# A change to a kernel

A Trainium2 kernel in Tile. Each change is traced through the code before it is run; then its result is given, and at the end why.

## The inputs

From the reference program:

~~~python
D_MODEL = 2048
BATCH = 1
SEQ = 256
DEPTH = 1
HEAD_DIM = 64
N_Q_HEADS = 16
N_KV_HEADS = 2
GQA_GROUP = N_Q_HEADS // N_KV_HEADS
ATTN_WIDTH = N_Q_HEADS * HEAD_DIM
KV_WIDTH = N_KV_HEADS * HEAD_DIM
WINDOW = 128
BLOCK = 128
MIX_WIDTH = D_MODEL
CONV_WIDTH = MIX_WIDTH - ATTN_WIDTH
CONV_GROUP_SIZE = 64
N_CONV_GROUPS = CONV_WIDTH // CONV_GROUP_SIZE
CONV_KERNEL = 31
IN_WIDTH = ATTN_WIDTH + 2 * KV_WIDTH + 2 * CONV_WIDTH
D_FF = 5632
LN_EPS = 1e-5
DEEPNORM_ALPHA = (2.0 * DEPTH) ** 0.25
DEEPNORM_BETA = (8.0 * DEPTH) ** -0.25
ATTN_SCALE = 1.0 / math.sqrt(HEAD_DIM)
kernel_name = "hymba_swa_sink_conformer_conv_macaron_deepnorm"
_drawn_inputs = setup_inputs
def setup_inputs(seed: int = 0) -> dict:
    key = jax.random.key(seed)
    ks = jax.random.split(key, 24)
    L = DEPTH
    nrm = lambda k, shape, s: jax.random.normal(k, shape, jnp.float32) * s
    gain = lambda k, n: 1.0 + nrm(k, (L, n), 0.02)
    return {
        "x": nrm(ks[0], (BATCH, SEQ, D_MODEL), 1.0),
        "ffn1_w_gate": nrm(ks[1], (L, D_MODEL, D_FF), D_MODEL ** -0.5),
        "ffn1_w_up": nrm(ks[2], (L, D_MODEL, D_FF), D_MODEL ** -0.5),
        "ffn1_w_down": nrm(ks[3], (L, D_FF, D_MODEL), D_FF ** -0.5 * DEEPNORM_BETA),
        "ln1_g": gain(ks[4], D_MODEL),
        "ln1_b": nrm(ks[5], (L, D_MODEL), 0.02),
        "w_in": nrm(ks[6], (L, D_MODEL, IN_WIDTH), D_MODEL ** -0.5),
        "b_in": nrm(ks[7], (L, IN_WIDTH), 0.02),
        "attn_sinks": nrm(ks[8], (L, N_Q_HEADS), 0.5),
        "conv_dw_w": nrm(ks[9], (L, CONV_KERNEL, CONV_WIDTH), CONV_KERNEL ** -0.5),
        "conv_dw_b": nrm(ks[10], (L, CONV_WIDTH), 0.02),
        "conv_ln_g": gain(ks[11], CONV_WIDTH),
        "conv_ln_b": nrm(ks[12], (L, CONV_WIDTH), 0.02),
        "w_out": nrm(ks[13], (L, MIX_WIDTH, D_MODEL), MIX_WIDTH ** -0.5 * DEEPNORM_BETA),
        "b_out": nrm(ks[14], (L, D_MODEL), 0.02),
        "ln2_g": gain(ks[15], D_MODEL),
        "ln2_b": nrm(ks[16], (L, D_MODEL), 0.02),
        "ffn2_w_gate": nrm(ks[17], (L, D_MODEL, D_FF), D_MODEL ** -0.5),
        "ffn2_w_up": nrm(ks[18], (L, D_MODEL, D_FF), D_MODEL ** -0.5),
        "ffn2_w_down": nrm(ks[19], (L, D_FF, D_MODEL), D_FF ** -0.5 * DEEPNORM_BETA),
        "ln3_g": gain(ks[20], D_MODEL),
        "ln3_b": nrm(ks[21], (L, D_MODEL), 0.02),
    }
def setup_inputs(seed=0):
    import zlib
    import numpy as np
    out = dict(_drawn_inputs(seed))
    spreads = {}
    factors = {'ln1_g': 2.81,
     'b_in': 6.866,
     'attn_sinks': 48.72,
     'conv_dw_b': 6.252,
     'conv_ln_g': 102.507,
     'conv_ln_b': 102.192,
     'b_out': 29.601,
     'ln2_g': 2.712,
     'ln2_b': 2.874,
     'ln3_g': 23.669,
     'ln3_b': 22.844,
     'ln1_b': 5.714}
    for name, (base, spread) in spreads.items():
        noise = np.random.default_rng([zlib.crc32(name.encode()), seed]).standard_normal(out[name].shape)
        drawn = base * np.exp(spread * noise) if base else spread * noise
        out[name] = __import__('jax').numpy.asarray(drawn.astype(out[name].dtype))
    for name, factor in factors.items():
        out[name] = (out[name] * factor).astype(out[name].dtype)
    return out
~~~

## The kernel

This version passes the check below.

~~~python
import math
from contextlib import ExitStack
import concourse.bass as bass
import concourse.tile as tile
from concourse import mybir
from concourse._compat import with_exitstack
from concourse.masks import make_identity
F32 = mybir.dt.float32
F32R = mybir.dt.float32r
BF16 = mybir.dt.bfloat16
I32 = mybir.dt.int32
AF = mybir.ActivationFunctionType
ALU = mybir.AluOpType
AX = mybir.AxisListType
PSUM = bass.MemoryType.PSUM
P = 128
D = 2048
S = 256
DFF = 5632
KT = D // P
JT = DFF // P
JA = 24
JT0 = 2
NC_ = D // 512
HD = 64
NT = 8
CK = 31
ALPHA = 2.0 ** 0.25
SCALE = 1.0 / math.sqrt(HD)
EPS = 1e-5
NEG = -1e30
RSQRT_SEED = float(0x5F3759DF)
RAW_BUFS = 4
RING = 8
LEAD = 7
SKEW = 6
BC = 6
ORDER = "ccqqccqqccqqcc"
CAP = 4.0
CONV_AT = (1, 3, 1)
HB = 5
FINE = 2
POOL_FIRST = (0, 1, 2, 4)
POOL_SPAN = (20, 84)
POOL_SHARE = (4, 7)
ZB = 5
LN_AT = ((5, 0, 0), (5, 0, 1), (6, 1, 0), (6, 2, 0), (6, 1, 1), (6, 3, 0), (6, 0, 2), (6, 2, 1), (7, 3, 1), (7, 0, 2), (7, 0, 2), (8, 0, 2))
ATT = (1, 1, 2, 2, 4, 6, 7)
ENGINES = {getattr(mybir.EngineType, e) for e in ("PE", "DVE", "Activation", "Pool", "SP")}
class Steps:
    def __init__(self, nc, pool, sources, pooled, xT, x_raw, xcat):
        self.nc, self.pool, self.sources, self.pooled = nc, pool, sources, pooled
        self.xT, self.x_raw, self.xcat = xT, x_raw, xcat
        self.loaded = self.open = self.whole = self.done = self.used = self.now = 0
        self.jobs, self.ready = [], {}
        self.later, self.background, self.backlog = [], None, 0.0
    def get_x(self, k0, nk):
        k = slice(k0, k0 + nk)
        self.nc.sync.dma_start(self.x_raw[:, k], self.xT[:, k, :])
        self.jobs.append((None, self.x_raw[:, k], self.xcat[:, k]))
    def get(self, raw, n, at, width):
        src = self.sources[n // 2][:, (n % 2) * 1024 + at : (n % 2) * 1024 + at + width]
        self.nc.sync.dma_start(raw[:, at : at + width], src)
        self.jobs.append((n, raw[:, at : at + width], at))
    def load(self):
        while self.open < RAW_BUFS and self.loaded < 2 * len(self.sources):
            n = self.loaded
            self.loaded += 1
            self.open += 1
            raw = self.pool.tile([P, 1024], F32, tag="raw", name=f"raw{n}", bufs=RAW_BUFS)
            pieces = 2 if n < FINE else 1
            for q in range(pieces):
                if n < KT // 2:
                    self.get_x(2 * n + q, 2 // pieces)
                self.get(raw, n, q * 512, 1024 // pieces)
            self.jobs.append(("free", None, None))
    def split(self):
        nc = self.nc
        n, raw, at = self.jobs.pop(0)
        if n is None:
            nc.scalar.copy(at[:, :, 0, :], raw)
            nc.vector.tensor_tensor(out=at[:, :, 1, :], in0=raw, in1=at[:, :, 0, :].bitcast(F32), op=ALU.subtract)
        else:
            if n not in self.ready:
                self.ready[n] = [
                    self.pool.tile([P, 1024], F32R, tag=t, name=f"{t}{n}", bufs=RING) for t in ("hi", "lo")
                ]
            cols = slice(at, at + raw.shape[1])
            hi, lo = (t[:, cols] for t in self.ready[n])
            nc.scalar.copy(hi, raw)
            eng = nc.gpsimd if n in self.pooled else nc.vector
            eng.tensor_tensor(out=lo, in0=raw, in1=hi.bitcast(F32), op=ALU.subtract)
            if eng is nc.vector:
                self.vector(1.14)
            if cols.stop == 1024:
                self.whole = n + 1
        while self.jobs and self.jobs[0][0] == "free":
            self.jobs.pop(0)
            self.open -= 1
            self.load()
    def ahead(self, most):
        while most > 0 and self.jobs:
            n = self.jobs[0][0]
            if n is not None and n >= min(self.used + LEAD, self.done + RING):
                break
            self.split()
            most -= 1
    def take(self):
        n = self.used
        self.used += 1
        while n >= self.whole:
            self.split()
        return self.ready.pop(n)
    def release(self):
        self.done += 1
    def at(self, delay, work, after=False):
        self.later.append((self.now + delay, after, work))
    def vector(self, us):
        self.backlog += us
    def tensor(self, us):
        self.backlog = max(0.0, self.backlog - us)
    def step(self, us=2.6):
        self.now += 1
        self.tensor(us)
        for after in (False, True):
            due = [x for x in self.later if x[0] <= self.now and x[1] == after]
            self.later = [x for x in self.later if not (x[0] <= self.now and x[1] == after)]
            for x in due:
                x[2]()
            if not after:
                self.ahead(2)
        if self.background is not None:
            self.background()
@with_exitstack
def hybrid_layer(
    ctx: ExitStack, tc: tile.TileContext, xT, x, wt1, wu1, wd1, win, wout, wt2, wu2, wd2,
    rows, ln_cols, b_in, b_tok, sinks, cw, cpar, out,
):
    nc = tc.nc
    const = ctx.enter_context(tc.tile_pool(name="const", bufs=1))
    small = ctx.enter_context(tc.tile_pool(name="small", bufs=4))
    wpool = ctx.enter_context(tc.tile_pool(name="wpool", bufs=1))
    act = ctx.enter_context(tc.tile_pool(name="act", bufs=1))
    psA = ctx.enter_context(tc.tile_pool(name="psA", bufs=2, space=PSUM))
    psB = ctx.enter_context(tc.tile_pool(name="psB", bufs=3, space=PSUM))
    psC = ctx.enter_context(tc.tile_pool(name="psC", bufs=1, space=PSUM))
    xcat = act.tile([P, KT, 2, S], F32R, tag="xcat", name="xcat0")
    sources = []
    def add_ffn(wt, wu, wd):
        sources.extend(wt[q] for q in range(4))
        for j0, j1 in ((0, JA), (JA, JT)):
            for j in range(max(j0, JT0), j1):
                sources.extend((wu[j, 0], wu[j, 1]))
            for c in range(NC_):
                sources.extend(wd[c, g] for g in range(j0 // 4, j1 // 4))
    add_ffn(wt1, wu1, wd1)
    first = 2 * len(sources)
    sources.extend(win[i] for i in range(26))
    for half in (0, 1):
        for c in range(NC_):
            sources.extend(wout[c, 2 * half + g] for g in range(2))
    second = 2 * len(sources)
    add_ffn(wt2, wu2, wd2)
    pooled = {first + i for i in range(*POOL_SPAN) if i * POOL_SHARE[0] % POOL_SHARE[1] < POOL_SHARE[0]}
    for n in (first, second):
        pooled |= {n + i for i in POOL_FIRST}
    xt = act.tile([P, 2, D], F32, tag="xt", name="xt")
    st = Steps(nc, wpool, sources, pooled, xT, xt.rearrange("p b (k n) -> p (b k) n", n=S), xcat)
    st.load()
    ident = const.tile([P, P], F32, name="ident")
    make_identity(nc, ident)
    ident_b = const.tile([P, P], BF16, name="ident_b")
    nc.gpsimd.tensor_copy(ident_b, ident)
    mask = const.tile([P, 3 * P], BF16, name="mask")
    nc.gpsimd.memset(mask, 0.0)
    for lo_, base, mult, step in ((0, 0, 1, -1), (P, -1, -1, 1), (2 * P, 0, 1, -1)):
        nc.gpsimd.affine_select(
            out=mask[:, lo_ : lo_ + P], in_=mask[:, lo_ : lo_ + P], compare_op=ALU.is_ge,
            fill=NEG, base=base, pattern=[[step, P]], channel_multiplier=mult,
        )
    bias = const.tile([P, 26], F32, name="bias")
    cw_sb = const.tile([P, NT, CK], F32, name="cw_sb")
    cp_sb = const.tile([P, 3, NT], F32, name="cp_sb")
    psink = const.tile([P, NT, 2, 2], F32, name="psink")
    nsink = const.tile([P, NT, 2, 2], F32, name="nsink")
    def load_constants():
        nc.sync.dma_start(bias, b_in)
        nc.sync.dma_start(cw_sb, cw)
        nc.sync.dma_start(cp_sb, cpar)
        nc.sync.dma_start(
            psink, sinks.rearrange("t b h -> (t b h)").partition_broadcast(P).rearrange("p (t b h) -> p t b h", t=NT, b=2)
        )
        nc.gpsimd.tensor_scalar(out=nsink, in0=psink, scalar1=-1.0, scalar2=None, op0=ALU.mult)
    def load_tokens(b):
        nc.sync.dma_start(xt[:, b], x[b * P : (b + 1) * P, :])
        st.at(4, lambda: nc.scalar.mul(xt[:, b], xt[:, b], ALPHA))
    def row_chunk(r, c, name):
        t = act.tile([P, 512], F32, tag="bc", name=name, bufs=BC)
        nc.sync.dma_start(t, rows[r, c * 512 : (c + 1) * 512].partition_broadcast(P))
        return t
    def evacuate(ps, b, c, factor, stats):
        y = xt[:, b, c * 512 : (c + 1) * 512]
        nc.vector.scalar_tensor_tensor(out=y, in0=ps, scalar=factor, in1=y, op0=ALU.mult, op1=ALU.add)
        st.vector(0.6)
        if stats is not None:
            nc.vector.bn_stats(out=stats[b][:, c, :], in_=y)
    def new_stats(name):
        return [small.tile([P, NC_, 6], F32, tag=f"st{b}", name=f"{name}{b}", bufs=1) for b in range(2)]
    def rsqrt(var, y, between=()):
        v = small.tile([P, 1], F32, tag="rs_v", name="rs_v")
        w = small.tile([P, 1], F32, tag="rs_w", name="rs_w")
        t = small.tile([P, 1], F32, tag="rs_t", name="rs_t")
        nc.vector.tensor_scalar(out=v, in0=var, scalar1=EPS, scalar2=None, op0=ALU.add)
        nc.vector.tensor_scalar(
            out=y.bitcast(I32), in0=v.bitcast(I32), scalar1=-0.5, scalar2=RSQRT_SEED,
            op0=ALU.mult, op1=ALU.add,
        )
        nc.vector.tensor_scalar(out=w, in0=v, scalar1=-0.5, scalar2=None, op0=ALU.mult)
        for _ in range(3):
            if between:
                between.pop(0)()
            nc.vector.tensor_scalar(out=t, in0=y, scalar1=y, scalar2=w, op0=ALU.mult, op1=ALU.mult)
            nc.vector.tensor_scalar(out=y, in0=t, scalar1=1.5, scalar2=y, op0=ALU.add, op1=ALU.mult)
    waiting = []
    def norm_to_features(b, stats, par, gcol, xc):
        mv, r = par[:, b, 0:2], par[:, b, 2:3]
        zs, tps = [], []
        def turn(c):
            if c % 2 == 0:
                tps.append(psA.tile([P, 2, 4, P], F32, tag="gu", name=f"tp{b}_{c}"))
            tp = tps[c // 2][:, c % 2]
            for k in range(4):
                nc.tensor.transpose(tp[:, k], zs[c][:, k * P : (k + 1) * P], ident)
        def scale(c):
            tp = tps[c // 2][:, c % 2]
            k4, cols = slice(4 * c, 4 * c + 4), slice(b * P, (b + 1) * P)
            full = zs[c].rearrange("p (k n) -> p k n", k=4)
            for k in range(4):
                g, be = (lnp[:, gcol + n, 4 * c + k : 4 * c + k + 1] for n in range(2))
                nc.scalar.activation(full[:, k], tp[:, k], AF.Identity, scale=g, bias=be)
            nc.scalar.copy(xc[:, k4, 0, cols], full)
            waiting.append(lambda: nc.vector.tensor_tensor(
                out=xc[:, k4, 1, cols], in0=full, in1=xc[:, k4, 0, cols].bitcast(F32), op=ALU.subtract
            ))
        def settle(most=9):
            for _ in range(min(most, len(waiting))):
                waiting.pop(0)()
        nc.vector.bn_aggr(out=mv, in_=stats[b].rearrange("p c s -> p (c s)"))
        rsqrt(mv[:, 1:2], r, waiting)
        settle()
        for c in range(NC_):
            z = act.tile([P, 512], F32, tag="z", name=f"z{b}_{c}", bufs=ZB)
            nc.vector.tensor_scalar(
                out=z, in0=xt[:, b, c * 512 : (c + 1) * 512], scalar1=mv[:, 0:1], scalar2=r,
                op0=ALU.subtract, op1=ALU.mult,
            )
            zs.append(z)
        for n, c, what in LN_AT:
            st.at(n, lambda c=c, what=what: (turn(c) if what == 0 else scale(c) if what == 1 else settle(1)))
    def residuals(par, row, more, eng, start, every):
        def scale():
            for b in range(2):
                nc.vector.tensor_scalar(
                    out=par[:, b, 3:4], in0=par[:, b, 2:3], scalar1=ALPHA, scalar2=None, op0=ALU.mult
                )
        st.at(start, scale)
        for c in range(NC_):
            at = start + 1 + c * every
            def get(c=c, at=at):
                g, be = row_chunk(row, c, f"rg{row}_{c}"), row_chunk(row + 1, c, f"rb{row}_{c}")
                bo = row_chunk(more, c, f"ro{row}_{c}") if more is not None else None
                ys = [xt[:, b, c * 512 : (c + 1) * 512] for b in range(2)]
                work = [lambda: nc.scalar.mul(be, be, ALPHA)]
                if more is not None:
                    work.append(lambda: eng.tensor_tensor(out=be, in0=be, in1=bo, op=ALU.add))
                for b in range(2):
                    work.append(lambda b=b: nc.vector.tensor_scalar(
                        out=ys[b], in0=ys[b], scalar1=par[:, b, 0:1], scalar2=par[:, b, 3:4],
                        op0=ALU.subtract, op1=ALU.mult,
                    ))
                    work.append(lambda b=b: eng.tensor_tensor(out=ys[b], in0=ys[b], in1=g, op=ALU.mult))
                    work.append(lambda b=b: eng.tensor_tensor(out=ys[b], in0=ys[b], in1=be, op=ALU.add))
                for n, x_ in enumerate(work):
                    st.at(2 + n, x_, True)
            st.at(at, get, True)
    def norm_to_rows(b, stats, par, gb, store):
        mv, r = par[:, b, 0:2], par[:, b, 2:3]
        nc.vector.bn_aggr(out=mv, in_=stats[b].rearrange("p c s -> p (c s)"))
        def scaled(c):
            y = xt[:, b, c * 512 : (c + 1) * 512]
            nc.vector.scalar_tensor_tensor(
                out=y, in0=y, scalar=mv[:, 0:1], in1=gb[c][0], op0=ALU.subtract, op1=ALU.mult
            )
        scaled(0)
        rsqrt(mv[:, 1:2], r, [lambda c=c: scaled(c) for c in range(1, NC_)])
        for c in range(NC_):
            y = xt[:, b, c * 512 : (c + 1) * 512]
            nc.vector.scalar_tensor_tensor(out=y, in0=y, scalar=r, in1=gb[c][1], op0=ALU.mult, op1=ALU.add)
            store(b, c, y)
    def mm3(ps, s_hi, s_lo, m_hi, m_lo, start, stop):
        nc.tensor.matmul(ps, s_hi, m_hi, start=start, stop=False)
        nc.tensor.matmul(ps, s_hi, m_lo, start=False, stop=False)
        nc.tensor.matmul(ps, s_lo, m_hi, start=False, stop=stop)
    def token_mm(ps, lhs, k0, t, nk, b, w):
        for q in range(2):
            k = 2 * t + q
            at = (slice(None), k0 + k, slice(b * P, (b + 1) * P))
            n = slice(q * 512, (q + 1) * 512)
            mm3(ps, lhs[0][at], lhs[1][at], w[0][:, n], w[1][:, n], k == 0, k == nk - 1)
    def token_group(xc, skew):
        lhs = (xc[:, :, 0, :], xc[:, :, 1, :])
        ps = [psB.tile([P, 512], F32, tag="acc", name=f"grp{b}") for b in range(2)]
        held = []
        for t in range(skew):
            held.append(st.take())
            token_mm(ps[0], lhs, 0, t, KT, 0, held[t])
            st.step()
        for t in range(skew):
            token_mm(ps[1], lhs, 0, t, KT, 1, held[t])
            st.release()
            st.step()
        for t in range(skew, KT // 2):
            w = st.take()
            for b in range(2):
                token_mm(ps[b], lhs, 0, t, KT, b, w)
            st.release()
            st.step()
        return ps
    def tokens_by(lhs, k0, nk, factor, stats, finish):
        half = nk // 2
        order = [(c, t) for c in range(NC_) for t in range(half)]
        skew = SKEW if finish is not None else 0
        held, sums = [], {}
        for n, (c, t) in enumerate(order):
            if t == 0:
                sums[c] = [psB.tile([P, 512], F32, tag="acc", name=f"acc{b}") for b in range(2)]
            w = st.take()
            token_mm(sums[c][0], lhs, k0, t, nk, 0, w)
            if t == half - 1:
                evacuate(sums[c][0], 0, c, factor, stats)
            if n >= len(order) - skew:
                held.append((c, t, w))
            else:
                token_mm(sums[c][1], lhs, k0, t, nk, 1, w)
                st.release()
            if t == half - 1 and not held:
                evacuate(sums[c][1], 1, c, factor, stats)
            if n == len(order) - 1 and skew:
                finish(0)
            st.step()
        for n, (c, t, w) in enumerate(held):
            token_mm(sums[c][1], lhs, k0, t, nk, 1, w)
            st.release()
            if t == half - 1:
                evacuate(sums[c][1], 1, c, factor, stats)
            if n == skew - 1:
                finish(1)
            st.step()
    def ffn(xc, tag, skew, begun, prepare, finish):
        with tc.tile_pool(name=f"ffn{tag}", bufs=2) as pool:
            for part, (j0, j1) in enumerate(((0, JA), (JA, JT))):
                n = j1 - j0
                hh = pool.tile([P, JA, S], F32R, tag="hh", name=f"hh{part}", bufs=1)
                hl = pool.tile([P, JA, S], F32R, tag="hl", name=f"hl{part}", bufs=1)
                if part == 0:
                    ps = token_group(xc, skew)
                    tp = psA.tile([P, 2, 512], F32, tag="gu", name="tph")
                    hts = []
                    def swiglu(ps=ps, hts=hts, pool=pool):
                        for b in range(2):
                            sl = pool.tile([P, S], F32, tag="sl", name="slt")
                            nc.scalar.activation(sl, ps[b][:, :S], AF.Silu)
                            ht = pool.tile([P, S], F32, tag="hf", name="ht")
                            nc.vector.tensor_tensor(out=ht, in0=sl, in1=ps[b][:, S:], op=ALU.mult)
                            hts.append(ht)
                    def turn(tp=tp, hts=hts, hh=hh, hl=hl):
                        for b in range(2):
                            for i in range(JT0):
                                nc.tensor.transpose(
                                    tp[:, i, b * P : (b + 1) * P], hts[b][:, i * P : (i + 1) * P], ident
                                )
                        nc.scalar.copy(hh[:, :JT0], tp[:, :, :S])
                        nc.vector.tensor_tensor(
                            out=hl[:, :JT0], in0=tp[:, :, :S], in1=hh[:, :JT0].bitcast(F32), op=ALU.subtract
                        )
                    swiglu()
                    st.at(2, turn)
                    begun()
                for j in range(JT0 if part == 0 else 0, n):
                    gu = psA.tile([P, 2, 512], F32, tag="gu", name="gu")
                    parts = []
                    for n4 in range(4):
                        m, h = divmod(n4, 2)
                        parts.append(st.take())
                        for q in range(8):
                            k = 8 * h + q
                            nc.tensor.matmul(
                                gu[:, m, :], parts[n4][0][:, q * P : (q + 1) * P],
                                xc[:, k].rearrange("p a n -> p (a n)"), start=k == 0, stop=False,
                            )
                        st.step(1.8)
                    for n4 in range(4):
                        m, h = divmod(n4, 2)
                        for q in range(8):
                            k = 8 * h + q
                            nc.tensor.matmul(
                                gu[:, m, S:], parts[n4][1][:, q * P : (q + 1) * P], xc[:, k, 0, :],
                                start=False, stop=k == KT - 1,
                            )
                        st.release()
                        if n4 == 1:
                            st.step(1.9)
                    corr = pool.tile([P, 2, S], F32, tag="corr", name="corr")
                    both = pool.tile([P, 2, S], F32, tag="both", name="both")
                    sl = pool.tile([P, S], F32, tag="sl", name="sl")
                    hf = pool.tile([P, S], F32, tag="hf", name="hf")
                    def gate(gu=gu, corr=corr, both=both, sl=sl):
                        nc.scalar.copy(corr, gu[:, :, S:])
                        nc.vector.tensor_tensor(out=both, in0=gu[:, :, :S], in1=corr, op=ALU.add)
                    def swish(both=both, sl=sl, hf=hf):
                        nc.scalar.activation(sl, both[:, 0], AF.Silu)
                        nc.vector.tensor_tensor(out=hf, in0=sl, in1=both[:, 1], op=ALU.mult)
                    def split(j=j, hf=hf, hh=hh, hl=hl):
                        nc.scalar.copy(hh[:, j], hf)
                        nc.vector.tensor_tensor(
                            out=hl[:, j], in0=hf, in1=hh[:, j].bitcast(F32), op=ALU.subtract
                        )
                    gate()
                    st.at(1, swish, True)
                    st.at(2, split, True)
                    st.step(1.9)
                if part == 1:
                    prepare(pool)
                stats = new_stats(f"st{tag}") if part == 1 else None
                tokens_by((hh, hl), 0, n, 0.5, stats, (lambda b: finish(b, stats)) if part == 1 else None)
    def params(name):
        return small.tile([P, 2, 4], F32, tag=name, name=name, bufs=1)
    lnp = const.tile([P, 4, KT], F32, name="lnp")
    const.tile([P, 8], F32, name="fill")
    def begun1():
        load_constants()
        nc.sync.dma_start(lnp, ln_cols)
        for b in range(2):
            st.at(8 + 4 * b, lambda b=b: load_tokens(b))
    x1 = act.tile([P, KT, 2, S], F32R, tag="xcat", name="xcat1")
    par1, par2, par3 = params("par1"), params("par2"), params("par3")
    ffn(xcat, "1", 0, begun1, lambda pool: None, lambda b, s: norm_to_features(b, s, par1, 0, x1))
    x2 = mixer(tc, nc, locals())
    rows3 = []
    def prepare3(pool):
        for c in range(NC_):
            g = pool.tile([P, 512], F32, tag=("corr", "both")[c % 2], name=f"g3{c}")
            nc.sync.dma_start(g, rows[5, c * 512 : (c + 1) * 512].partition_broadcast(P))
            rows3.append((g, row_chunk(6, c, f"b3{c}")))
    def store(b, c, y):
        nc.sync.dma_start(out[b * P : (b + 1) * P, c * 512 : (c + 1) * 512], y)
    ffn(
        x2, "2", SKEW, lambda: residuals(par2, 3, None, nc.vector, 4, 6), prepare3,
        lambda b, s: norm_to_rows(b, s, par3, rows3, store),
    )
def mixer(tc, nc, env):
    act, small, psA, psB, st = env["act"], env["small"], env["psA"], env["psB"], env["st"]
    xt, x1, mm3, tokens_by = env["xt"], env["x1"], env["mm3"], env["tokens_by"]
    bias, cw_sb, cp_sb, nsink, psink = (env[k] for k in ("bias", "cw_sb", "cp_sb", "nsink", "psink"))
    ident, ident_b, mask = env["ident"], env["ident_b"], env["mask"]
    blk = [slice(b * P, (b + 1) * P) for b in range(2)]
    with tc.tile_pool(name="mix", bufs=1) as pool:
        mh = pool.tile([P, 2 * NT, S], F32R, name="mh")
        ml = pool.tile([P, 2 * NT, S], F32R, name="ml")
        cv = pool.tile([P, NT, S], F32, name="cv")
        bk = act.tile([P, 512], F32, tag="bc", name="bk", bufs=BC)
        nc.sync.dma_start(bk, env["b_tok"].partition_broadcast(P))
        grp = env["token_group"](x1, SKEW)
        kvq = pool.tile([P, 2, 512], F32, name="kvq")
        kT = pool.tile([P, S], F32, name="kT")
        qTs = {t: pool.tile([P, S], F32, tag="qT", name="qT", bufs=3) for t in range(2)}
        v = [kvq[:, b, P : 2 * P] for b in range(2)]
        for b in range(2):
            nc.vector.tensor_tensor(out=kvq[:, b], in0=grp[b], in1=bk, op=ALU.add)
        def turn_first():
            tq = psA.tile([P, 2, 512], F32, tag="gu", name="tq")
            for b in range(2):
                for n, col in enumerate((0, 2, 3)):
                    nc.tensor.transpose(
                        tq[:, n // 2, (n % 2) * S + b * P : (n % 2) * S + (b + 1) * P],
                        kvq[:, b, col * P : (col + 1) * P], ident,
                    )
            nc.scalar.copy(kT, tq[:, 0, :S])
            nc.scalar.copy(qTs[0], tq[:, 0, S:])
            nc.scalar.copy(qTs[1], tq[:, 1, :S])
            attend(0)
            st.at(3, lambda: attend(1))
        st.at(1, turn_first)
        env["residuals"](env["par1"], 0, 2, nc.gpsimd, 3, 8)
        def features(ps):
            for half in range(2):
                w = st.take()
                for q in range(8):
                    k = 8 * half + q
                    n = slice(q * P, (q + 1) * P)
                    mm3(ps, w[0][:, n], w[1][:, n], x1[:, k, 0, :], x1[:, k, 1, :], k == 0, k == KT - 1)
                st.release()
                if half == 0:
                    st.step()
        hcs = [pool.tile([P, CK - 1 + S], F32, name=f"hc{i}") for i in range(HB)]
        for hc in hcs:
            nc.gpsimd.memset(hc[:, : CK - 1], 0.0)
        chains, todo = [], []
        def taps():
            while st.backlog < CAP:
                if not chains:
                    if len(todo) < 2:
                        return
                    for u in range(2):
                        i, hc = todo.pop(0)
                        acc = (psB.tile([P, 512], F32, tag="acc", name="conv") if u else env["psC"].tile([P, 512], F32, tag="conv", name="conv"))[:, :S]
                        chains.append([lambda k=k, i=i, hc=hc, acc=acc: tap(k, i, hc, acc) for k in range(CK)])
                for chain in chains[:]:
                    chain.pop(0)()
                    st.vector(0.4)
                    if not chain:
                        chains.remove(chain)
        def tap(k, i, hc, acc):
            if k == 0:
                nc.scalar.activation(
                    acc, hc[:, :S], AF.Identity, scale=cw_sb[:, i, 0:1], bias=cp_sb[:, 0, i : i + 1]
                )
            else:
                nc.vector.scalar_tensor_tensor(
                    out=acc if k < CK - 1 else cv[:, i], in0=hc[:, k : k + S], scalar=cw_sb[:, i, k : k + 1],
                    in1=acc, op0=ALU.mult, op1=ALU.add,
                )
        def glu(i, ps):
            hc = hcs[i % HB]
            sg = pool.tile([P, S], F32, tag="sg", name="sg", bufs=2)
            nc.scalar.activation(sg, ps[:, S:], AF.Sigmoid, bias=bias[:, 18 + i : 19 + i])
            nc.vector.scalar_tensor_tensor(
                out=hc[:, CK - 1 :], in0=ps[:, :S], scalar=bias[:, 10 + i : 11 + i], in1=sg,
                op0=ALU.add, op1=ALU.mult,
            )
            st.vector(0.4)
            todo.append((i, hc))
        spans = [slice(0, P), slice(P, 3 * P)]
        def attend(i):
            qT = qTs.pop(i)
            sc = psA.tile([P, 2, 512], F32, tag="gu", name="sc")
            rows = [slice(h * HD, (h + 1) * HD) for h in range(2)]
            for h in range(2):
                nc.tensor.matmul(sc[:, h, : 3 * P], ident_b, mask, start=True, stop=False)
            for h, r in enumerate(rows):
                nc.tensor.matmul(sc[:, h, :P], qT[r, :P], kT[r, :P], start=False, stop=False)
            for h, r in enumerate(rows):
                nc.tensor.matmul(sc[:, h, P : 3 * P], qT[r, P:], kT[r, :], start=False, stop=True)
            mx = small.tile([P, 2, 2], F32, tag="mx", name="mx")
            nm = small.tile([P, 2, 2], F32, tag="nm", name="nm")
            se = small.tile([P, 2, 2], F32, tag="se", name="se")
            sm = small.tile([P, 2, 2], F32, tag="sm", name="sm")
            pr = pool.tile([P, 2, 3 * P], F32, tag="pr", name="pr", bufs=2)
            pT = pool.tile([P, 2, 3 * P], F32, tag="pT", name="pT", bufs=2)
            tps = []
            st.tensor(1.6)
            def most():
                for b in range(2):
                    nc.vector.tensor_reduce(out=mx[:, b], in_=sc[:, :, spans[b]], axis=AX.X, op=ALU.max)
                nc.vector.scalar_tensor_tensor(
                    out=nm, in0=mx, scalar=-SCALE, in1=nsink[:, i], op0=ALU.mult, op1=ALU.min
                )
                nc.vector.tensor_tensor(out=se, in0=psink[:, i], in1=nm, op=ALU.add)
                st.vector(1.5)
            def exps():
                for h in range(2):
                    for b in range(2):
                        nc.scalar.activation(
                            pr[:, h, spans[b]], sc[:, h, spans[b]], AF.Exp, bias=nm[:, b, h : h + 1], scale=SCALE,
                            accum_out=sm[:, b, h : h + 1],
                        )
                nc.scalar.activation(se, se, AF.Exp)
            def shares():
                nc.vector.tensor_tensor(out=sm, in0=sm, in1=se, op=ALU.add)
                nc.vector.reciprocal(sm, sm)
                st.vector(0.3)
            def divide():
                for h in range(2):
                    for b in range(2):
                        nc.scalar.mul(pr[:, h, spans[b]], pr[:, h, spans[b]], sm[:, b, h : h + 1])
            def turn():
                tp = psA.tile([P, 2, 512], F32, tag="gu", name="tp")
                for h in range(2):
                    for n in range(3):
                        nc.tensor.transpose(
                            tp[:, h, n * P : (n + 1) * P], pr[:, h, n * P : (n + 1) * P], ident
                        )
                nc.scalar.copy(pT, tp[:, :, : 3 * P])
                st.tensor(0.7)
                tps.append(tp)
            def values():
                o = tps[0][:, :, 3 * P :]
                st.tensor(0.9)
                rows = [slice(h * HD, (h + 1) * HD) for h in range(2)]
                for n, (ob, vb, start, stop) in enumerate(((0, 0, True, True), (1, 0, True, False), (1, 1, False, True))):
                    for h, r in enumerate(rows):
                        nc.tensor.matmul(o[r, ob], v[vb][:, r], pT[:, h, n * P : (n + 1) * P], start=start, stop=stop)
            def keep():
                o = tps[0][:, :, 3 * P :]
                m = [x_[:, i].rearrange("p (b n) -> p b n", b=2) for x_ in (mh, ml)]
                nc.scalar.copy(m[0], o)
                nc.vector.tensor_tensor(out=m[1], in0=o, in1=m[0].bitcast(F32), op=ALU.subtract)
                st.vector(0.35)
            for n, (work, after) in zip(
                ATT, ((most, False), (exps, True), (shares, False), (divide, True), (turn, False), (values, False), (keep, False))
            ):
                st.at(n, work, after)
        st.background = taps
        nconv, nq = 0, 2
        for kind in ORDER:
            ps = psB.tile([P, 512], F32, tag="acc", name=f"in_{kind}")
            features(ps[:, :S])
            if kind == "c":
                st.step()
                features(ps[:, S:])
                glu(nconv, ps)
                nconv += 1
                st.step()
            else:
                qTs[nq] = pool.tile([P, S], F32, tag="qT", name="qT", bufs=3)
                nc.scalar.activation(qTs[nq], ps[:, :S], AF.Identity, bias=bias[:, nq : nq + 1])
                st.at(2, lambda i=nq: attend(i))
                nq += 1
                st.step()
        while st.later and any(x_[0] - st.now < 12 for x_ in st.later):
            st.step()
        def channel_norm(b):
            tk = psA.tile([P, 2, 512], F32, tag="gu", name="tk")
            cst = small.tile([P, 2, 6], F32, tag="cst", name="cst")
            mv = small.tile([P, 2], F32, tag="mv", name=f"cmv{b}")
            r = small.tile([P, 1], F32, tag="cr", name=f"cr{b}")
            for i in range(NT):
                nc.tensor.transpose(
                    tk[:, i // 4, (i % 4) * P : (i % 4 + 1) * P], cv[:, i, blk[b]], ident
                )
            def normed():
                for c in range(2):
                    nc.vector.bn_stats(out=cst[:, c], in_=tk[:, c])
                nc.vector.bn_aggr(out=mv, in_=cst.rearrange("p c s -> p (c s)"))
                env["rsqrt"](mv[:, 1:2], r)
                for c in range(2):
                    nc.vector.tensor_scalar(
                        out=cv[:, 4 * c : 4 * c + 4, blk[b]], in0=tk[:, c].rearrange("p (i n) -> p i n", i=4),
                        scalar1=mv[:, 0:1], scalar2=r, op0=ALU.subtract, op1=ALU.mult,
                    )
            def swish():
                zt = psA.tile([P, 2, 512], F32, tag="gu", name="zt")
                for i in range(NT):
                    nc.tensor.transpose(zt[:, i // 4, (i % 4) * P : (i % 4 + 1) * P], cv[:, i, blk[b]], ident)
                for c in range(2):
                    sw = act.tile([P, 4, P], F32, tag="z", name="sw", bufs=ZB)
                    for n in range(4):
                        i = 4 * c + n
                        nc.scalar.activation(
                            sw[:, n], zt[:, c, n * P : (n + 1) * P], AF.Silu,
                            bias=cp_sb[:, 2, i : i + 1], scale=cp_sb[:, 1, i : i + 1],
                        )
                    m = [x_[:, NT + 4 * c : NT + 4 * c + 4, blk[b]] for x_ in (mh, ml)]
                    nc.scalar.copy(m[0], sw)
                    nc.vector.tensor_tensor(out=m[1], in0=sw, in1=m[0].bitcast(F32), op=ALU.subtract)
            st.at(CONV_AT[0], normed)
            st.at(CONV_AT[1], swish)
        def conv_end():
            if chains or todo:
                return taps()
            st.background = None
            channel_norm(0)
            st.at(CONV_AT[2], lambda: channel_norm(1))
        st.background = conv_end
        tokens_by((mh, ml), 0, NT, 1.0, None, None)
        while st.background is not None:
            st.step()
        while any(x_[0] - st.now < 8 for x_ in st.later):
            st.step()
        stats = env["new_stats"]("stm")
        x2 = act.tile([P, KT, 2, S], F32R, tag="xcat", name="xcat2")
        tokens_by(
            (mh, ml), NT, NT, 1.0, stats, lambda b: env["norm_to_features"](b, stats, env["par2"], 2, x2)
        )
    return x2
def _layout(inputs):
    import numpy as np
    f = {k: np.asarray(v) for k, v in inputs.items()}
    x = f["x"][0]
    def cols(w, n):
        return w.reshape(KT, P, n, P).transpose(2, 1, 0, 3).reshape(n, P, KT * P)
    def rows_of(w):
        n = w.shape[0] // (4 * P)
        m = w.shape[1] // 512
        return w.reshape(n, 4, P, m, 512).transpose(3, 0, 2, 1, 4).reshape(m, n, P, 2048)
    def up(g, u):
        return np.stack([cols(g, JT), cols(u, JT)], axis=1)
    def up_tok(g, u):
        return rows_of(np.concatenate([g[:, : JT0 * P], u[:, : JT0 * P]], axis=1))[0]
    heads = np.stack([np.arange(NT), np.arange(NT) + NT], axis=1)
    qcols = (heads.reshape(-1)[:, None] * HD + np.arange(HD)).reshape(-1)
    order = np.concatenate([qcols, np.arange(1024, 3328)])
    w_in, b_in = f["w_in"][0][:, order], f["b_in"][0][order]
    win = cols(w_in, 26)
    seq, nc_, nq = [], 0, 2
    for kind in ORDER:
        if kind == "c":
            seq += [10 + nc_, 18 + nc_]
            nc_ += 1
        else:
            seq.append(nq)
            nq += 1
    first = np.concatenate([np.arange(1024, 1280), np.arange(2 * P)])
    w_out = f["w_out"][0]
    w_out = np.concatenate([w_out[qcols], w_out[1024:]], axis=0)
    return {
        "xT": x.T.reshape(KT, P, S).transpose(1, 0, 2),
        "x": x,
        "wt1": up_tok(f["ffn1_w_gate"][0], f["ffn1_w_up"][0]),
        "wu1": up(f["ffn1_w_gate"][0], f["ffn1_w_up"][0]),
        "wd1": rows_of(f["ffn1_w_down"][0]),
        "win": np.concatenate([rows_of(w_in[:, first])[0], win[seq]]),
        "wout": rows_of(w_out),
        "wt2": up_tok(f["ffn2_w_gate"][0], f["ffn2_w_up"][0]),
        "wu2": up(f["ffn2_w_gate"][0], f["ffn2_w_up"][0]),
        "wd2": rows_of(f["ffn2_w_down"][0]),
        "rows": np.stack([f[k][0] for k in ("ln1_g", "ln1_b", "b_out", "ln2_g", "ln2_b", "ln3_g", "ln3_b")]),
        "ln_cols": np.stack(
            [f[k][0].reshape(KT, P).T for k in ("ln1_g", "ln1_b", "ln2_g", "ln2_b")], axis=1
        ),
        "b_in": b_in.reshape(26, P).T,
        "b_tok": b_in[first],
        "sinks": np.stack([f["attn_sinks"][0].reshape(2, NT).T] * 2, axis=1),
        "cw": f["conv_dw_w"][0].T.reshape(NT, P, CK).transpose(1, 0, 2),
        "cpar": np.stack([f[k][0].reshape(NT, P).T for k in ("conv_dw_b", "conv_ln_g", "conv_ln_b")], axis=1),
    }
def kernel(**inputs):
    import numpy as np
    import concourse.bacc as bacc
    from concourse.bass_utils import run_bass_kernel_spmd as run
    nc = bacc.Bacc("TRN2", target_bir_lowering=False, num_devices=1, dynamic_dma_scratch_size=1024)
    arrays, args = {}, []
    for name, a in _layout(inputs).items():
        a = np.ascontiguousarray(a)
        arrays[f"in_{name}"] = a
        args.append(nc.dram_tensor(f"in_{name}", a.shape, mybir.dt.from_np(a.dtype), kind="ExternalInput").ap())
    args.append(nc.dram_tensor("out_0", (S, D), F32, kind="ExternalOutput").ap())
    with tile.TileContext(nc) as tc:
        with tc.manual_schedule(engines=ENGINES):
            hybrid_layer(tc, *args)
    r = run(nc, [arrays], core_ids=[0])
    return r.results[0]["out_0"].reshape(1, S, D)
~~~

## The check

Each version is built for the chip and then run in the instruction-level simulator with its race detector on. The run must end, and the outputs must be finite and agree with the reference within bounds. A version can fail by a data race, a semaphore race, a deadlock, NaN or inf, wrong values, a read of memory that it has not written, or a refusal by the build. The simulator fills memory that was never written with NaN and refuses most reads of bytes that still belong to an earlier tile. Tile gives a tile its slot at its first write; tiles of one tag take their slots in the order in which the code first writes them, while other ready work may be reordered; a deadlock over slots is found when the kernel is built. The race detector takes semaphore waits and drains, with what follows from them, as order. Queue order serves between TensorE's matmuls and transposes, except in the row-tile case below; on another engine it does not order a compute instruction's write after an earlier compute instruction's read, whatever the distance. It also counts as data races, when nothing orders them, two engines on one PSUM bank and 32-partition quadrant, reads included; two matmuls from different row tiles of one tiling mode into one bank and quadrant; and two Pool instructions in which different Q7 cores both read or both write the same 16 partitions, the cores being counted from each operand's start partition. A wait on an engine's compute instruction covers its earlier compute instructions. Most reads of SBUF or PSUM bytes last written under another tensor's name are refused, padding included.

## Change 1, to the kernel above

~~~diff
--- before.py
+++ after.py
@@ -40,11 +40,14 @@
 CONV_AT = (1, 3, 1)
 HB = 5
 FINE = 2
-POOL_FIRST = (0, 1, 2, 4)
+POOL_FIRST = ()
 POOL_SPAN = (20, 84)
 POOL_SHARE = (4, 7)
 ZB = 5
-LN_AT = ((5, 0, 0), (5, 0, 1), (6, 1, 0), (6, 2, 0), (6, 1, 1), (6, 3, 0), (6, 0, 2), (6, 2, 1), (7, 3, 1), (7, 0, 2), (7, 0, 2), (8, 0, 2))
+LN_AT = (
+    {0: "z0 z1 z2 z3", 5: "t0 t1 | s0", 6: "t2 | s1 l0", 7: "t3 l1 | s2", 8: "l2 | s3", 9: "l3"},
+    {0: "z0 z1", 4: "z2 z3", 5: "t0 t1 | s0", 6: "t2 l0 | s1", 7: "t3 l1 | s2", 8: "l2 | s3", 9: "l3"},
+)
 ATT = (1, 1, 2, 2, 4, 6, 7)
 ENGINES = {getattr(mybir.EngineType, e) for e in ("PE", "DVE", "Activation", "Pool", "SP")}
 class Steps:
@@ -221,10 +224,9 @@
                 between.pop(0)()
             nc.vector.tensor_scalar(out=t, in0=y, scalar1=y, scalar2=w, op0=ALU.mult, op1=ALU.mult)
             nc.vector.tensor_scalar(out=y, in0=t, scalar1=1.5, scalar2=y, op0=ALU.add, op1=ALU.mult)
-    waiting = []
     def norm_to_features(b, stats, par, gcol, xc):
         mv, r = par[:, b, 0:2], par[:, b, 2:3]
-        zs, tps = [], []
+        zs, tps = {}, []
         def turn(c):
             if c % 2 == 0:
                 tps.append(psA.tile([P, 2, 4, P], F32, tag="gu", name=f"tp{b}_{c}"))
@@ -239,24 +241,24 @@
                 g, be = (lnp[:, gcol + n, 4 * c + k : 4 * c + k + 1] for n in range(2))
                 nc.scalar.activation(full[:, k], tp[:, k], AF.Identity, scale=g, bias=be)
             nc.scalar.copy(xc[:, k4, 0, cols], full)
-            waiting.append(lambda: nc.vector.tensor_tensor(
+            lows[c] = lambda: nc.vector.tensor_tensor(
                 out=xc[:, k4, 1, cols], in0=full, in1=xc[:, k4, 0, cols].bitcast(F32), op=ALU.subtract
-            ))
-        def settle(most=9):
-            for _ in range(min(most, len(waiting))):
-                waiting.pop(0)()
-        nc.vector.bn_aggr(out=mv, in_=stats[b].rearrange("p c s -> p (c s)"))
-        rsqrt(mv[:, 1:2], r, waiting)
-        settle()
-        for c in range(NC_):
-            z = act.tile([P, 512], F32, tag="z", name=f"z{b}_{c}", bufs=ZB)
+            )
+        def centre(c):
+            zs[c] = act.tile([P, 512], F32, tag="z", name=f"z{b}_{c}", bufs=ZB)
             nc.vector.tensor_scalar(
-                out=z, in0=xt[:, b, c * 512 : (c + 1) * 512], scalar1=mv[:, 0:1], scalar2=r,
+                out=zs[c], in0=xt[:, b, c * 512 : (c + 1) * 512], scalar1=mv[:, 0:1], scalar2=r,
                 op0=ALU.subtract, op1=ALU.mult,
             )
-            zs.append(z)
-        for n, c, what in LN_AT:
-            st.at(n, lambda c=c, what=what: (turn(c) if what == 0 else scale(c) if what == 1 else settle(1)))
+        lows = {}
+        parts = {"z": centre, "t": turn, "s": scale, "l": lambda c: lows[c]()}
+        nc.vector.bn_aggr(out=mv, in_=stats[b].rearrange("p c s -> p (c s)"))
+        rsqrt(mv[:, 1:2], r)
+        for at, plan in LN_AT[b].items():
+            for late, names in enumerate(plan.split("|")):
+                for name in names.split():
+                    work = lambda part=parts[name[0]], c=int(name[1]): part(c)
+                    work() if at == 0 else st.at(at, work, late == 1)
     def residuals(par, row, more, eng, start, every):
         def scale():
             for b in range(2):
~~~

### Trace

**Step 1. The hunks in order.**
- Constants: `POOL_FIRST` becomes `()`, which touches only the set `pooled`. `LN_AT` becomes two dictionaries, one per token block.
- The list `waiting` goes. `zs` becomes a dictionary.
- `scale` stores its low-part subtraction in `lows[c]` instead of queueing it.
- `settle` and the z loop go. `centre(c)` makes one z tile (tag `z`, 5 buffers, 2 KiB per partition). A loop over `LN_AT[b]` runs or delays centre, turn, scale and low. Buffers touched: tag `z`, tag `gu` (psA, two slots of two banks), `xc` (x1 or x2), `par`, `xt`.

**Step 2. Names and parsing.** Is any removed name still used? `waiting` and `settle` were used only inside `norm_to_features`. `rsqrt(mv[:, 1:2], r)` takes the default `between=()`, and `if between:` is false, so nothing is popped. `"t0 t1 | s0".split("|")` gives an early list t0, t1 and a late list s0. The lambda binds `part` and `c` as defaults, so late binding does no harm. `lows` is assigned before the loop calls anything. All pieces 0 to 3 of z, t, s and l appear once in each dictionary.

**Step 3. The clock.** Let `now` be T when `finish(0)` runs at `n == len(order) - 1`. The following `st.step()` gives T+1. Held trips n=0..4 step to T+2..T+6. Trip n=5 evacuates, calls `finish(1)` at now=T+6, and then steps to T+7. Both callers use skew 6: ffn1 part 1 has 40 entries in `order`, the mixer's second call 16.

Block 0:
- T: z0 z1 z2 z3.
- T+5: t0 t1, late s0.
- T+6: t2, late s1 l0.
- T+7: t3 l1, late s2.
- T+8: l2, late s3.
- T+9: l3.

Block 1, from T+6:
- T+6: z0 z1.
- T+10: z2 z3.
- T+11: t0 t1, late s0.
- T+12: t2 l0, late s1.
- T+13: t3 l1, late s2.
- T+14: l2, late s3.
- T+15: l3.

Each l follows its own s in both lists, so `lows[c]` always exists. Each s follows its t, and each t its z.

**Step 4. Slots of tag `z`.** Does a sixth tile get written while five are still held by code that comes later? Block 0 takes four slots. At T+6 block 1's z0 takes the fifth and z1 needs z0_0's slot. The accessors of z0_0 are t0, the activations and copy of s0, and l0. The l0 stands in the late list of block 0's step 6, and `step` runs late items before it returns; `finish(1)` comes in the next held trip. So every reader of z0_0 precedes z1_1 in code. At T+10, z1_2 needs z0_1 (last reader l1, T+7) and z1_3 needs z0_2 (l2, T+8). No slot waits on later code. The mixer's `sw` tiles share the tag and the size, but their readers are emitted in `swish` before the second `tokens_by`.

**Step 5. Same-engine reuse of a z slot.** l0 reads z0_0 on VectorE and `centre(1)` writes the same bytes on VectorE. Queue order does not serve for a write after a read. Between them stand `bn_aggr` and the rsqrt chain, where `y` is read as a pointer scalar right after it is written; the Trainium skill's VectorE page says such a read needs a semaphore even on the same engine, and Tile draws those. A wait on a VectorE instruction after l0 covers l0. For z1_2 and z1_3, Tile's release of a slot depends on all its accessors, so l1 and l2 are tracked dependencies too.

**Step 6. PSUM slots of `gu`.** tp0_0 is first written at T+5 and last read by s1 at T+6 late. tp0_2 runs from T+6 to s3 at T+8 late. tp1_0 is first written at T+11 and tp1_2 at T+12, both after those reads. The next user is `turn_first` at T+22 in the mixer, or the first `gu` of ffn2 after its token group; the last norm read is s3 at T+14. Within one tile, `tps[c // 2][:, c % 2]` is 4·128·4 = 2048 bytes, one bank per c. So a turn of c=1 and a scale of c=0 use different banks, and each scale depends on its own turn. Nothing overlaps a bank across engines undeclared.

**Step 7. Does `token_group` read `xc` before it is written?** It starts at now=T+7. Its first loop reads block 0, k=2t, 2t+1, so chunk t//2.
- t=0 at T+7 needs s0 (T+5) and l0 (T+6).
- t=2 at T+9 needs l1 (T+7).
- t=4 at T+11 needs l2 (T+8).

Six steps lead to T+13. The second loop reads block 1:
- t=0 at T+13 needs s0 (T+11 late) and l0 (T+12).
- t=2 at T+15 needs l1 (T+13).
- t=4 at T+17 needs l2 (T+14).

The last loop, t=6 at T+19, needs chunk 3 of both blocks: T+9 and T+15. The tightest margin is one step, and the writer still comes first in code.

**Step 8. Moved reads of `xt` and `par`.** Block 1's z2 and z3 now read `xt`, `mv` and `r` at T+10. Who overwrites `xt`? `residuals` is called only after `token_group` (T+21), in both callers, and its first `xt` write is later still. It writes `par[:, b, 3:4]`, a different column. The values are still those of `finish(1)`.

**Step 9. `POOL_FIRST = ()`.** Four splits per section go from GpSimd to VectorE with SBUF operands and the same subtraction, which is legal there and gives the same numbers. The hi/lo ring is unchanged: `take` holds at most six unreleased tiles against `RING = 8`. The extra `self.vector(1.14)` raises `backlog`, which paces `taps`; could a late chain read `hcs[0]` after glu(5) overwrites it? The added 4.56 µs at most arises around the token group, where 14 steps drain 2.6 each against about 1.14 per tile. Two convolution inputs, eight more steps, pass before `todo` reaches two. The backlog is back at its former floor by then, so the pacing is unchanged. The `second` entries are split after the background has ended: in the first output half `used + 7` stays below `second`.

**Step 10. Removed flush.** The old code flushed leftover lows at block 1's start. Now l1, l2 and l3 of block 0 come at T+7 to T+9, before their readers in step 7. The deferred tiles come from `act` and `psA`, which stay open when the mixer's pool closes.

**Step 11. Weighing.** No fault was found. The riskiest new access is z1_1 taking z0_0's slot at T+6; it is closed by `6: "t2 | s1 l0"` in block 0's plan, which puts the last reader one trip ahead of `finish(1)`. The next is the low-part read by block 1's t=0, closed by `6: "t2 l0 | s1"`. The forecast is a pass.

Verdict before the run: it passes the check (chance of passing: 93 in 100).

### Result

The version passed the check.

## Why change 1 passed

A near version deadlocked:

~~~text
DeadlockException: Deadlock detected!
Tile raw275_6256 (needed by I-6257, InstDMACopy from kernel.py::63) is waiting for a slot of tag 'raw' of pool 'wpool' (bufs=4); all of that tag's slots are held by raw271_6132, raw272_6144, raw273_6165, raw274_6188.
Tile z1_3_6223 (needed by I-6224, InstTensorScalarPtr from kernel.py::253) is waiting for a slot of tag 'z' of pool 'act' (bufs=5); all of that tag's slots are held by z0_2_6106, z0_3_6108, z1_0_6217, z1_1_6219, z1_2_6221.
If the tiles on a line above must be live at the same time, raise bufs= for their tag or give some of them another tag.
  line 748, in kernel: with tile.TileContext(nc) as tc:
~~~

From that version to this one (the hunks that bear on the fault; one other is left out):

~~~diff
--- before.py
+++ after.py
@@ -45,5 +45,8 @@
 POOL_SHARE = (4, 7)
 ZB = 5
-LN_AT = ((5, 0, 0), (5, 0, 1), (5, 1, 0), (6, 1, 1), (6, 2, 0), (6, 0, 2), (7, 2, 1), (7, 3, 0), (7, 0, 2), (8, 3, 1), (8, 0, 2), (9, 0, 2))
+LN_AT = (
+    {0: "z0 z1 z2 z3", 5: "t0 t1 | s0", 6: "t2 | s1 l0", 7: "t3 l1 | s2", 8: "l2 | s3", 9: "l3"},
+    {0: "z0 z1", 4: "z2 z3", 5: "t0 t1 | s0", 6: "t2 l0 | s1", 7: "t3 l1 | s2", 8: "l2 | s3", 9: "l3"},
+)
 ATT = (1, 1, 2, 2, 4, 6, 7)
 ENGINES = {getattr(mybir.EngineType, e) for e in ("PE", "DVE", "Activation", "Pool", "SP")}
@@ -240,22 +242,22 @@
                 nc.scalar.activation(full[:, k], tp[:, k], AF.Identity, scale=g, bias=be)
             nc.scalar.copy(xc[:, k4, 0, cols], full)
-            waiting.append(lambda: nc.vector.tensor_tensor(
+            lows[c] = lambda: nc.vector.tensor_tensor(
                 out=xc[:, k4, 1, cols], in0=full, in1=xc[:, k4, 0, cols].bitcast(F32), op=ALU.subtract
-            ))
-        def settle(most=9):
-            for _ in range(min(most, len(waiting))):
-                waiting.pop(0)()
-        nc.vector.bn_aggr(out=mv, in_=stats[b].rearrange("p c s -> p (c s)"))
-        rsqrt(mv[:, 1:2], r, waiting)
-        settle()
-        for c in range(NC_):
-            z = act.tile([P, 512], F32, tag="z", name=f"z{b}_{c}", bufs=ZB)
+            )
+        def centre(c):
+            zs[c] = act.tile([P, 512], F32, tag="z", name=f"z{b}_{c}", bufs=ZB)
             nc.vector.tensor_scalar(
-                out=z, in0=xt[:, b, c * 512 : (c + 1) * 512], scalar1=mv[:, 0:1], scalar2=r,
+                out=zs[c], in0=xt[:, b, c * 512 : (c + 1) * 512], scalar1=mv[:, 0:1], scalar2=r,
                 op0=ALU.subtract, op1=ALU.mult,
             )
-            zs.append(z)
-        for n, c, what in LN_AT:
-            st.at(n, lambda c=c, what=what: (turn(c) if what == 0 else scale(c) if what == 1 else settle(1)), what == 1)
+        lows = {}
+        parts = {"z": centre, "t": turn, "s": scale, "l": lambda c: lows[c]()}
+        nc.vector.bn_aggr(out=mv, in_=stats[b].rearrange("p c s -> p (c s)"))
+        rsqrt(mv[:, 1:2], r)
+        for at, plan in LN_AT[b].items():
+            for late, names in enumerate(plan.split("|")):
+                for name in names.split():
+                    work = lambda part=parts[name[0]], c=int(name[1]): part(c)
+                    work() if at == 0 else st.at(at, work, late == 1)
     def residuals(par, row, more, eng, start, every):
         def scale():
~~~

The break point is tag `z`, with `ZB = 5` buffers against eight tiles per norm. `finish(1)` runs six steps after `finish(0)`, so z1_3 needs the slot of z0_2, whose last readers are `scale(2)` and its low-part subtraction.

In the near version, `(7, 2, 1)` put `scale(2)` at T+7. Its loop `for c in range(NC_)` wrote all four z tiles of block 1 at T+6. By then only z0_0 and z0_1 were finished, the second after the flush in `rsqrt(mv[:, 1:2], r, waiting)`. The message shows exactly this: z1_3 waits while z0_2, z0_3, z1_0, z1_1 and z1_2 hold the five slots. The reader that would free z0_2 comes later in the code. The waiting raw275 is likely a consequence.

This version writes only z0 and z1 at T+6. `4: "z2 z3"` moves the others to T+10. Block 0's `7: "t3 l1 | s2"` and `8: "l2 | s3"` finish z0_1 at T+7 and z0_2 at T+8. For z1_1, `6: "t2 | s1 l0"` frees z0_0 in time.

The kernel before the change was protected by its early `(6, 2, 1)` and by the flush before the z loop. The rule, that slots go in the code's order of first writes, comes from the check; the message agrees.

On a chip. No chip run of this version is shown, and a pass in the simulator leaves that open.

The trace in hindsight. The forecast was right, and step 4 decided it: it follows z1_1, z1_2 and z1_3 to l0, l1 and l2 at T+6, T+7 and T+8.

Step 9 is false in a detail: "eight more steps, pass before `todo` reaches two". The second `glu` comes after seven steps (four for the first "c", three for the second); `taps` can first act on it in the eighth. Its claim on pacing rests on an estimate of `backlog`.

Step 11 ranks z1_1 first, while the near run failed at z1_3, which `4: "z2 z3"` protects; step 4 had closed it.

The pass settles, for the simulator, the slots, the order of low-part reads in step 7 and the moved Pool splits in step 9.

To carry over. When delayed work is rescheduled around a tag with fewer buffers than tiles, list for each reused slot the step of its last reader and the step of the new tile's first write, late lists included. Where `manual_schedule` fixes the order of the engine that runs both, as here on VectorE, the reader must come first in the code for every tile, above all the last one.
